# A change to a kernel

A Trainium2 kernel in raw Bass for eight cores. Each change is traced through the code before it is run; then its result is given, and at the end why.

## The inputs

From the reference program:

~~~python
D_MODEL = 2048
BATCH = 4
SEQ = 4096
DEPTH = 1
N_META = 16
ROPE_THETA = 10000.0
NORM_EPS = 1e-6
DA_HEADS = 4
DA_HEAD_DIM = 128
DA_V_DIM = 2 * DA_HEAD_DIM
DA_Q_WIDTH = DA_HEADS * 2 * DA_HEAD_DIM
DA_V_WIDTH = DA_HEADS * DA_V_DIM
Q_BLOCK = 128
RET_HEADS = 4
RET_QK_DIM = 256
RET_V_DIM = 256
RET_QK_WIDTH = RET_HEADS * RET_QK_DIM
RET_V_WIDTH = RET_HEADS * RET_V_DIM
CHUNK = 128
D_FF = 4 * D_MODEL
IN_WIDTH = 2 * DA_Q_WIDTH + DA_V_WIDTH + 2 * RET_QK_WIDTH + 2 * RET_V_WIDTH + 2 * D_MODEL
kernel_name = 'hybrid_diffattn_retention_gated_block'
def setup_inputs(seed: int = 0) -> dict:
    key = jax.random.key(seed)
    ks = jax.random.split(key, 16)
    f32 = jnp.float32
    def w(k, shape, fan_in):
        return jax.random.normal(k, shape, f32) * fan_in ** -0.5
    def gain(k, shape):
        return 1.0 + 0.02 * jax.random.normal(k, shape, f32)
    return {
        'x': jax.random.normal(ks[0], (BATCH, SEQ, D_MODEL), f32),
        'meta_tokens': jax.random.normal(ks[1], (N_META, D_MODEL), f32),
        'norm1_g': gain(ks[2], (DEPTH, D_MODEL)),
        'w_in': w(ks[3], (DEPTH, D_MODEL, IN_WIDTH), D_MODEL),
        'lam_q1': 0.1 * jax.random.normal(ks[4], (DEPTH, DA_HEAD_DIM), f32),
        'lam_k1': 0.1 * jax.random.normal(ks[5], (DEPTH, DA_HEAD_DIM), f32),
        'lam_q2': 0.1 * jax.random.normal(ks[6], (DEPTH, DA_HEAD_DIM), f32),
        'lam_k2': 0.1 * jax.random.normal(ks[7], (DEPTH, DA_HEAD_DIM), f32),
        'da_subln_g': gain(ks[8], (DEPTH, DA_V_DIM)),
        'w_pa': w(ks[9], (DEPTH, DA_V_WIDTH, D_MODEL), DA_V_WIDTH),
        'w_pr': w(ks[10], (DEPTH, RET_V_WIDTH, D_MODEL), RET_V_WIDTH),
        'w_o': w(ks[11], (DEPTH, D_MODEL, D_MODEL), D_MODEL),
        'norm2_g': gain(ks[12], (DEPTH, D_MODEL)),
        'w_up': w(ks[13], (DEPTH, D_MODEL, D_FF), D_MODEL),
        'w_down': w(ks[14], (DEPTH, D_FF, D_MODEL), D_FF),
        'normf_g': gain(ks[15], (D_MODEL,)),
    }
~~~

## The kernel

This version passes the check below. Parts that the changes do not touch are left out, as marked.

~~~python
import contextlib
import math
import numpy as np
import concourse.bass as bass
import concourse.mybir as mybir
from concourse.bass_utils import run_bass_kernel_spmd
F32 = mybir.dt.float32
BF16 = mybir.dt.bfloat16
AF = mybir.ActivationFunctionType
ALU = mybir.AluOpType
AXX = mybir.AxisListType.X
D = 2048
NOWN = 2048
# ... lines 14 to 16 left out
EPS = 1e-6
# ... lines 18 to 25 left out
C_NH = C_EP + 4
# ... lines 27 to 32 left out
SEQN = {key: n for n, key in enumerate(SEQ)}
# ... lines 34 to 36 left out
NST = 3
# ... lines 38 to 155 left out
def first_steps():
    eng, dur, need, rank, main = {}, {}, {}, {}, []
    size = {}
    def add(op, engine, length, after, prio=5, kb=0):
        eng[op], dur[op], need[op], rank[op] = engine, length, [a for a in after if a is not None], prio
        size[op] = kb
# ... lines 162 to 208 left out
        after = GATE_AFTER.get(b, ("gg", b - 3, 3, 1))
        add(("lg", b), "POOL", 1.2, [after], 1, 2048)
    last_rope = []
    def rope(br, p, hd, ti):
        n = 1.0 if ti != META else 0.35
        table = ("lr",) if ti == META else ("lt", SEQN[(br, hd, ti)])
        mm = ("d" if br == "da" else "r") + p
        for b in range(2):
            add(("rm", br, p, hd, ti, b), "DVE", 1.45 * n, [(mm, hd, ti, b), table] + last_rope[-1:], 3)
        after = [("rm", br, p, hd, ti, 0), ("rm", br, p, hd, ti, 1)]
# ... lines 219 to 274 left out
    def recurrence(hd, j):
        before = ("uu", hd, j - 1, 3) if j else ("uu", hd, META, 0)
        for cc in range(4):
# ... lines 278 to 289 left out
            rz = [("rz", (4 * hd + j - 1) // 4, (4 * hd + j - 1) % 4)] if 4 * hd + j > 0 else []
# ... lines 291 to 324 left out
    for b in range(NGB):
        for j in range(4):
            for q in range(2):
                n = 8 * b + 2 * j + q
                pe_main(("gg", b, j, q), 3.5, [("lg", b), ("lx", SEQN[("da", 3, 2 * j)])])
                prev = [("sh", (n - 2) // 8, (n - 2) // 2 % 4, (n - 2) % 2)] if n >= 2 else [("b4", 3, 3, 3), ("rz", 3, 3), ("kw",) + ROTS[-1], ("kw",) + ROTS[-2]]
                add(("sg", b, j, q), "ACT", 0.65, [("gg", b, j, q)] + prev, 4)
                prev = [("ss", (n - 4) // 8, (n - 4) // 2 % 4, (n - 4) % 2)] if n >= 4 else [("rz", 3, 3), ("kw",) + ROTS[-1], ("kw",) + ROTS[-2]]
                add(("sh", b, j, q), "DVE", 0.45, [("sg", b, j, q)] + prev, 4)
                add(("ss", b, j, q), "SP", 0.1, [("sh", b, j, q)], 1, 128)
    cum = [0.0]
    for op in main:
        cum.append(cum[-1] + dur[op])
    for hd in range(4):
        first = cum[mark[(hd, 2)]]
        if hd < 3:
            last = cum[mark[("da", hd + 1)]] - 14.0
        else:
            last = cum[mark[("ret", 4)]] + 230.0
        costs = [0.4 + width(i, g) / 512.0 for i, g in GROUPS]
        tot, acc, at = sum(costs), 0.0, 0
        for k, (i, g) in enumerate(GROUPS):
            goal = first + (last - first) * acc / tot
# ... lines 348 to 355 left out
            old = [("s3",) + divmod(bn - NST, 16), ("f4",) + divmod(bn - NST, 16)] if bn >= NST else []
            old += [("c2",) + divmod(bn - NST, 16) + (len(ATT[(bn - NST) % 16]) - 1,)] if bn >= NST else []
            for c in range(2):
                add(("qk", hd, i, g, c), "PE", 0.24 + (0.12 if g == 0 else 0.0), tiles + [main[at]], 6)
                add(("mn", hd, i, g, c), "DVE", 0.1 + 0.62 * w, [("qk", hd, i, g, c)] + old, 1)
                wr = [("tr", ohd) + GROUPS[ok]] if n >= NR else []
                add(("ex", hd, i, g, c), "ACT", 0.3 + 0.62 * w, [("mn", hd, i, g, c)] + wr + old, 1)
        av_n = 0
        for i in range(16):
# ... lines 365 to 369 left out
            for g in range(G):
# ... lines 371 to 376 left out
                add(("tr", hd, i, g), "PE", 0.26, [("c2", hd, i, g)], 1)
                add(("at", hd, i, g), "ACT", 0.15 + 0.5 * w, [("tr", hd, i, g)] + back(2, "av"), 1)
                wr = [("f4",) + divmod(bn - 2, 16)] if bn >= 2 and g == 0 else []
                add(("av", hd, i, g), "PE", 0.48, [("at", hd, i, g)] + [("vc", hd, t, 0 if t == META else 3) for t in kt_tiles(i, g)] + wr, 1)
            two = [("tt",) + divmod(bn - 2, 16)] if bn >= 2 else []
            add(("f1", hd, i), "ACT", 0.65, [("av", hd, i, g) for g in range(G)] + two, 1)
            add(("f3", hd, i), "POOL", 0.9, [("f1", hd, i)], 0)
            add(("f4", hd, i), "DVE", 0.55, [("f3", hd, i)], 1)
            add(("tt", hd, i), "PE", 0.13, [("f4", hd, i)], 2)
            o = 4 * hd + i // 4
# ... lines 387 to 394 stand in the diff
    if k in ("dk", "dq", "rk", "rq"):
        return [("rm", "da" if k[0] == "d" else "ret", k[1]) + op[1:]]
    if k == "rg":
        return [("th",) + op[1:], ("gm",) + op[1:]]
    if k == "qk":
# ... lines 400 to 402 left out
    return [({"nt": "nv", "dv": "vc", "rv": "vs", "rt": "tc", "ru": "uu", "tr": "at", "tt": "ot", "ra": "am", "rc": "rx",
              "gg": "sg"}[k],) + op[1:]]
def first_plan():
    eng, dur, need, rank, main, size = first_steps()
    left = {op: len(set(a)) for op, a in need.items()}
    users = {op: [] for op in need}
    for op, a in need.items():
        for b in set(a):
            users[b].append(op)
    seq = {op: n for n, op in enumerate(need)}
    end, free = {}, {e: 0.0 for e in ("PE", "ACT", "DVE", "POOL", "SP")}
# ... lines 414 to 417 left out
    bank, plan, dma = {}, [], 0.0
    def release(op, t):
        waiting[eng[op]].append((t, rank[op], seq[op], op))
# ... lines 421 to 432 left out
    while len(plan) < total:
        best = None
        for e in ("ACT", "DVE", "POOL", "SP"):
# ... lines 436 to 444 left out
        for x in waiting["PE"]:
            if x[3] not in mainpos or mainpos[x[3]] == nextmain:
                pc.append((max(free["PE"], x[0], 0.0 if x[3][0] == "av" else bt), x[1], x[2], x))
# ... lines 448 to 475 left out
class Waits:
# ... lines 477 to 480 left out
    def wait_ge(self, sem, value):
        if self.most.get(id(sem), 0) < value:
            self.most[id(sem)] = value
            self.flush()
            self.held = (sem, value)
# ... lines 486 to 489 left out
    def on(self, ins):
        if self.held is not None:
            ins._wait_ge(*self.held)
            self.held = None
        return ins
    def dma(self, out, in_):
        self.flush()
        return self.h.dma_start(out=out, in_=in_)
def build():
# ... lines 499 to 508 left out
    gb_d = dram("gb", [128, 3, D], F32, "ExternalInput")
# ... lines 510 to 514 left out
    w_o = dram("w_o", [8, 128, 4096], F32, "ExternalInput")
# ... lines 516 to 519 left out
    oaT_d = dram("oaT_d", [128, 8, NOWN], BF16, "Internal")
    orrT_d = dram("orrT_d", [128, 8, NOWN], BF16, "Internal")
    sig_d = dram("sig_d", [32, 4, 128, 512], BF16, "Internal")
    h1_d = dram("h1_d", [NOWN, D], F32, "Internal")
    h2_d = dram("h2_d", [NOWN, D], F32, "Internal")
    hnT_d = dram("hnT_d", [128, 16, NOWN], BF16, "Internal")
    plan, bank, _, _ = first_plan()
    with contextlib.ExitStack() as gs:
        def sem(name):
            return gs.enter_context(nc.semaphore(name))
# ... lines 530 to 532 left out
        top = {"o": base}
        def tile(name, shape, dt):
            n = int(np.prod(shape[1:])) * (4 if dt is F32 else 2)
            off = top["o"]
            top["o"] = off + (n + 31) // 32 * 32
            assert top["o"] <= nc.sbuf_usable_end, (name, top["o"])
            return nc.alloc_sbuf_tensor_at("sb_" + name, shape, dt, offset=off)
        def area(size, after=None):
# ... lines 541 to 552 left out
        negh = cst[:, C_NH:C_NH + 1]
        a_w0 = area(8192)
        a_w5 = area(8192)
        a_w1 = area(8192)
        a_kv = area(4096 + 16448 + 16896 + 8192 + 20480)
        a_lo = area(32768)
        a_hi = area(32768)
        a_xw = area(32768)
        a_att = area(10464)
        a_rm = area(1152)
        a_ret = area(5184)
        a_rq = area(4096)
# ... lines 565 to 660 left out
        s_gs = [sem("d_gsg%d" % i) for i in range(4)]
        s_mz = sem("d_mz")
        s_oat, s_ort, s_la, s_lo = sem("d_oat"), sem("d_ort"), sem("d_la"), sem("d_lo")
# ... lines 664 to 842 left out
        def act_first(h, w):
            w.wait_ge(s_cst, 16)
            for op in plan:
# ... lines 846 to 863 left out
                elif k == "vs":
# ... lines 865 to 872 left out
                    w.on(h.activation(out=rvb[rbuf(ti)][:, cc, :], in_=PS[bank[("rv", hd, ti, cc)]][:, 0:256], func=AF.Copy,
                                      scale=cst[:, zc:zc + 1])).then_inc(S["vs"], 1)
                elif k == "tc":
# ... lines 876 to 881 left out
                    dst, src = rkt[rbuf(ti)][:, :, :], pv.rearrange("p (c d) -> p c d", c=4)
                    if ti == META:
                        dst, src = rkt[rbuf(ti)][:, 0, :], pv[:, 0:256]
# ... lines 885 to 918 left out
                elif k == "ex":
# ... lines 920 to 926 left out
                    w.on(h.activation(out=pr[slot(hd, i, g)][:, c, 0:wd], in_=PS[bank[("qk", hd, i, g, c)]][:, 0:wd], func=AF.Exp,
                                      scale=-1.0, bias=mn[i % NST][:, c, g:g + 1],
# ... lines 929 to 937 left out
                elif k == "c1":
# ... lines 939 to 944 left out
                    w.on(h.activation(out=p1[gnum(hd, i, g) % 2][:, 0:wd], in_=pr[slot(hd, i, g)][:, 0, 0:wd], func=AF.Copy,
                                      scale=ab[i % NST][:, 0, g:g + 1])).then_inc(S["c1"], 1)
# ... lines 947 to 999 left out
        def dve_first(h, w):
            w.wait_ge(s_cst, 16)
            for op in plan:
# ... lines 1003 to 1026 left out
                elif k == "rm":
# ... lines 1028 to 1036 left out
                    else:
                        nq = SEQN[(br, hd, ti)]
                        w.wait_ge(s_rt[nq % 2], 16 * (nq // 2 + 1))
                        wd, cos, sin = 512, rt[nq % 2][:, 0, :], rt[nq % 2][:, 1, :]
                    mm = ("d" if br == "da" else "r") + p
# ... lines 1042 to 1044 left out
                    if br == "da" and p == "q":
                        w.on(h.scalar_tensor_tensor(out=by_cos[:, 0:wd], in0=ps, scalar=SC, in1=cos, op0=ALU.mult, op1=ALU.mult))
                        w.on(h.scalar_tensor_tensor(out=by_sin[:, 0:wd], in0=ps, scalar=SC, in1=sin, op0=ALU.mult,
                                                    op1=ALU.mult)).then_inc(S["rm"], 1)
                    else:
                        w.on(h.tensor_tensor(out=by_cos[:, 0:wd], in0=ps, in1=cos, op=ALU.mult))
                        w.on(h.tensor_tensor(out=by_sin[:, 0:wd], in0=ps, in1=sin, op=ALU.mult)).then_inc(S["rm"], 1)
                elif k == "vc":
                    _, hd, ti, cc = op
                    w.wait_ge(*done(("av", hd - 1) + last_g if hd else ("nt", 32, 1)))
# ... lines 1055 to 1057 left out
                elif k == "gm":
# ... lines 1059 to 1063 left out
                    w.on(h.scalar_tensor_tensor(out=sg[:, cc, :], in0=thb[:], scalar=1.0, in1=PS[bank[("rg", hd, ti, cc)]][:, 0:256],
                                                op0=ALU.add, op1=ALU.mult)).then_inc(S["gm"], 1)
                elif k == "am":
# ... lines 1067 to 1071 left out
                    w.on(h.tensor_tensor(out=smk[cc % 2][:], in0=PS[bank[("ra", hd, j, cc)]][:, 0:256], in1=rtab, op=ALU.mult)).then_inc(S["am"], 1)
# ... lines 1073 to 1086 left out
                elif k == "b4":
# ... lines 1088 to 1090 left out
                    w.on(h.scalar_tensor_tensor(out=onb[cc % 2][:], in0=PS[bank[("rb", hd, j, cc)]][:, 0:256], scalar=rst[cc % 2][:, 2:3],
                                                in1=sg[:, cc, :], op0=ALU.mult, op1=ALU.mult)).then_inc(S["b4"], 1)
# ... lines 1093 to 1098 left out
                elif k == "s1":
# ... lines 1100 to 1102 left out
                    w.on(h.tensor_reduce(out=sst[i % NST][:, 0:2], in_=mn[i % NST][:, :, 0:G], axis=AXX, op=ALU.min)).then_inc(S["s1"], 1)
                elif k == "s3":
# ... lines 1105 to 1118 left out
                    w.on(h.tensor_scalar(out=ab[q][:, 1, 0:G], in0=wg[q][:, 1, 0:G], scalar1=sst[q][:, 5:6], scalar2=neglam[:, 0:1],
                                         op0=ALU.mult, op1=ALU.mult)).then_inc(S["s3"], 1)
                elif k == "c2":
# ... lines 1122 to 1125 left out
                    w.on(h.scalar_tensor_tensor(out=P_[:, 0, 0:wd], in0=P_[:, 1, 0:wd], scalar=ab[i % NST][:, 1, g:g + 1],
                                                in1=p1[gnum(hd, i, g) % 2][:, 0:wd], op0=ALU.mult, op1=ALU.add)).then_inc(S["c2"], 1)
                elif k == "f4":
                    _, hd, i = op
                    w.wait_ge(*done(("f3", hd, i)))
                    w.on(h.scalar_tensor_tensor(out=oab[i % 2][:], in0=PS[KO + i % 2][:, 0:256], scalar=sst[i % NST][:, 0:1], in1=gs8,
                                                op0=ALU.mult, op1=ALU.mult)).then_inc(S["f4"], 1)
                elif k == "sh":
                    n = num[op] - 1
                    if n >= 4:
                        w.wait_ge(s_gs[n % 4], 16 * (n // 4))
# ... lines 1137 to 1143 left out
        def pool_first(h, w):
# ... lines 1145 to 1148 left out
            for op in plan:
                k = op[0]
                if k == "lw":
# ... lines 1152 to 1158 left out
                    src = w_da[hd, "kvq".index(pc)] if br == "da" else w_ret[hd, "kvqg".index(pc)]
                    w.dma(wsl[s][:, :, :].rearrange("p a c -> p (a c)"), src).then_inc(s_w[s], 16)
                elif k == "lg":
                    b = op[1]
                    w.wait_ge(*done(GATE_AFTER.get(b, ("gg", b - 3, 3, 1))))
                    w.dma(gw[b % 3][:, :, :].rearrange("p a c -> p (a c)"), w_gate[b]).then_inc(s_w[(5, 0, 1)[b % 3]], 16)
                elif k == "n3":
                    c = op[1]
                    w.wait_ge(*done(("n1", c)))
                    w.on(h.tensor_scalar(out=st4[c % NXB][:, 1:2], in0=st4[c % NXB][:, 0:1], scalar1=1.0 / D, scalar2=EPS,
                                         op0=ALU.mult, op1=ALU.add)).then_inc(S["n3"], 1)
                    w.wait_ge(S["n3"], 2 * num[op] - 1)
                    w.on(h.tensor_tensor(out=st4[c % NXB][:, 2:3], in0=st4[c % NXB][:, 1:2], in1=negh, op=ALU.pow)).then_inc(S["n3"], 1)
# ... lines 1172 to 1195 left out
                elif k == "b3":
# ... lines 1197 to 1199 left out
                    w.on(h.tensor_scalar(out=st[:, 1:2], in0=st[:, 0:1], scalar1=4.0 / 256, scalar2=cst[:, C_EP + hd:C_EP + hd + 1],
                                         op0=ALU.mult, op1=ALU.add)).then_inc(S["b3"], 1)
                    w.wait_ge(S["b3"], 2 * num[op] - 1)
                    w.on(h.tensor_tensor(out=st[:, 2:3], in0=st[:, 1:2], in1=negh, op=ALU.pow)).then_inc(S["b3"], 1)
                elif k == "f3":
# ... lines 1205 to 1210 left out
                    w.on(h.tensor_tensor(out=st[:, 0:1], in0=st[:, 7:8], in1=negh, op=ALU.pow)).then_inc(S["f3"], 1)
        def sp_first(h, w):
            w.dma(cst[:], cst_d[:, :]).then_inc(s_cst, 16)
            for op in plan:
                k = op[0]
                if k == "xl":
# ... lines 1217 to 1224 left out
                    if c == 0:
                        w.dma(g1[:], gb_d[:, 0, :]).then_inc(s_g1, 16)
# ... lines 1227 to 1260 left out
                elif k == "kw":
                    _, p, hd, ti = op
                    u = op[1:]
                    w.wait_ge(*done(("av", hd - 1) + last_g if hd else ("nt", 32, 1)))
# ... lines 1265 to 1270 left out
                elif k == "os":
                    _, hd, j = op
                    w.wait_ge(*done(("ot", hd, 4 * j + 3)))
                    w.dma(oaT_d[:, 2 * hd:2 * hd + 2, 512 * j:512 * j + 512], oat[:, :, :]).then_inc(s_oat, 16)
                elif k == "rz":
                    _, hd, j = op
                    w.wait_ge(*done(("rx", hd, j, 3)))
                    w.dma(orrT_d[:, 2 * hd:2 * hd + 2, 512 * j:512 * j + 512], ort[:, :, :]).then_inc(s_ort, 16)
                elif k == "ss":
                    _, blk, j, q = op
                    n = num[("sh", blk, j, q)] - 1
# ... lines 1282 to 1293 stand in the diff
        top["o"] = a_lo
        mlo = tile("mlo", [128, 8, NOWN], BF16)
        assert top["o"] <= a_hi
        top["o"] = a_hi
        mhi = tile("mhi", [128, 8, NOWN], BF16)
        top["o"] = a_w1
# ... lines 1300 to 1305 left out
        top["o"] = a_att
        p_m1 = [tile("pm1%d" % i, [128, 512], F32) for i in range(2)]
        p_m2 = [tile("pm2%d" % i, [128, 512], F32) for i in range(2)]
        s_pw = [sem("d_pw%d" % i) for i in range(2)]
        s_ps = [sem("d_ps%d" % i) for i in range(4)]
        s_ow = [sem("d_ow%d" % i) for i in range(4)]
        M = {k: sem("m_" + k) for k in ("pa", "pr", "m1", "m2", "mo")}
        UNITS = [(k, j, q) for k in range(8) for j in range(4) for q in range(2)]
# ... lines 1314 to 1321 stand in the diff
                    b = 2 * (u % 4) + r
                    if u >= 4:
                        w.wait_ge(M[m], u - 3)
                    else:
                        last = last_on[b]
                        for e in read_by(last) if last[0] != "av" else [("f4",) + last[1:3]]:
                            w.wait_ge(*done(e))
                    for kc in range(8):
                        ins = w.on(h.matmul(PS[b], p_w[k % 2][:, r, kc, q * 128:(q + 1) * 128], src[:, kc, j * 512:(j + 1) * 512],
                                            start=(kc == 0), stop=(kc == 7)))
                    ins.then_inc(M[name], 1)
        def dve_branch(h, w):
            w.wait_ge(*done(("tt", 3, 15)))
            w.wait_ge(s_oat, 16 * 16)
            for u in range(64):
# ... lines 1337 to 1341 left out
                w.on(h.tensor_tensor(out=p_m1[u % 2][:], in0=PS[b], in1=p_s[u % 4][:, 0, :], op=ALU.mult)).then_inc(M["m1"], 1)
                w.wait_ge(M["pr"], u + 1)
                w.on(h.tensor_tensor(out=p_m2[u % 2][:], in0=PS[b + 1], in1=p_s[u % 4][:, 1, :], op=ALU.mult)).then_inc(M["m2"], 1)
        def pool_branch(h, w):
            def weights(k):
                if k >= 2:
                    w.wait_ge(M["pr"], 8 * (k - 1))
                else:
                    w.wait_ge(*done(("gg", 14 + k, 3, 1)))
                w.dma(p_w[k % 2][:, 0, :, :].rearrange("p a c -> p (a c)"), w_pa[k]).then_inc(s_pw[k % 2], 16)
                w.dma(p_w[k % 2][:, 1, :, :].rearrange("p a c -> p (a c)"), w_pr[k]).then_inc(s_pw[k % 2], 16)
            weights(0)
            weights(1)
            for u, (k, j, q) in enumerate(UNITS):
                if j == 0 and q == 0 and 1 <= k < 7:
# ... lines 1357 to 1362 stand in the diff
                w.wait_ge(M["m1"], u + 1)
# ... lines 1364 to 1370 stand in the diff
            for u, (k, j, q) in enumerate(UNITS):
                if u >= 4:
                    w.wait_ge(M["m1"], u - 3)
                    w.wait_ge(M["m2"], u - 3)
                n = 64 + 8 * k + 2 * j + q
                w.wait_ge(s_gs[n % 4], 16 * (n // 4 + 1))
                for r in range(2):
# ... lines 1378 to 1384 stand in the diff
        o_h = [tile("oh%d" % i, [128, D], F32) for i in range(4)]
# ... lines 1386 to 1394 stand in the diff
        s_oT = [sem("d_oT%d" % i) for i in range(2)]
        O = {k: sem("o_" + k) for k in ("mm", "ad", "sq", "pw", "xn", "tr", "e0", "e1")}
        OU = [(c, nb) for nb in range(4) for c in range(4)] + [(c, nb) for c in range(4, 13) for nb in range(4)]
# ... lines 1398 to 1404 stand in the diff
                    w.wait_ge(O["e%d" % half], c)
                else:
                    w.wait_ge(M["m%d" % (half + 1)], 64)
                w.wait_ge(O["xn"], c + 1)
                pv = PS[6 + half].bitcast(BF16)
                for k in range(8):
                    kc = half * 8 + k
                    ins = w.on(h.transpose(pv[:, k * 128:(k + 1) * 128], o_n[c % 2][:, kc * 128:(kc + 1) * 128], ident))
                ins.then_inc(O["tr"], 1)
        def pe_out(h, w):
            for k, (c, nb) in enumerate(OU):
                b = k % 6
                if k >= 6:
                    w.wait_ge(O["ad"], k - 5)
                else:
                    w.wait_ge(M["m%d" % (b % 2 + 1)], 61 + b // 2)
                w.wait_ge(M["mo"], 56 + 2 * (c // 4) + 2)
                for half in range(2):
                    w.wait_ge(s_ow[nb], 32)
                    for kc in range(16):
# ... lines 1425 to 1432 stand in the diff
                w.wait_ge(O["tr"], 2 * (c - 2) + 2)
            else:
                w.wait_ge(M["mo"], 64)
            w.on(h.activation(out=o_n[c % 2][:], in_=o_h[c % 4][:], func=AF.Square, accum_out=o_s[c % 4][:, 0:1])).then_inc(O["sq"], 1)
        def act_evict(h, w, c):
            if c >= 2:
                w.wait_ge(s_oT[c % 2], 16 * (c // 2))
            w.wait_ge(O["tr"], 2 * c + 1)
            pv = PS[6].bitcast(BF16)
            w.on(h.activation(out=o_T[c % 2][:, 0:8, :], in_=pv.rearrange("p (k t) -> p k t", k=8), func=AF.Copy)).then_inc(O["e0"], 1)
# ... lines 1443 to 1447 left out
        def dve_norm(h, w, c):
            w.wait_ge(s_og, 16)
            w.wait_ge(O["pw"], 2 * c + 2)
            w.on(h.scalar_tensor_tensor(out=o_n[c % 2][:], in0=o_h[c % 4][:], scalar=o_s[c % 4][:, 2:3], in1=o_g[:], op0=ALU.mult,
                                        op1=ALU.mult)).then_inc(O["xn"], 1)
        def dve_evict(h, w, c):
            if c >= 2:
                w.wait_ge(s_oT[c % 2], 16 * (c // 2))
            elif c == 0:
                w.wait_ge(M["pa"], 64)
            w.wait_ge(O["tr"], 2 * c + 2)
            pv = PS[7].bitcast(BF16)
            w.on(h.tensor_copy(out=o_T[c % 2][:, 8:16, :], in_=pv.rearrange("p (k t) -> p k t", k=8))).then_inc(O["e1"], 1)
        def dve_out(h, w):
            for k, (c, nb) in enumerate(OU):
                w.wait_ge(s_oin[c % 4], 16 * (c // 4 + 1))
# ... lines 1464 to 1473 stand in the diff
            w.on(h.tensor_scalar(out=s[:, 1:2], in0=s[:, 0:1], scalar1=1.0 / D, scalar2=EPS, op0=ALU.mult, op1=ALU.add)).then_inc(O["pw"], 1)
            w.wait_ge(O["pw"], 2 * c + 1)
            w.on(h.tensor_tensor(out=s[:, 2:3], in0=s[:, 1:2], in1=negh, op=ALU.pow)).then_inc(O["pw"], 1)
        def pool_out(h, w):
            mlp_weights(w, 0)
            mlp_weights(w, 1)
            for c in range(16):
                pool_norm(h, w, c)
# ... lines 1482 to 1490 stand in the diff
                    w.wait_ge(s_oh[c % 4], 16 * (c // 4))
                w.dma(o_h[c % 4][:], xin[c * 128:(c + 1) * 128, :]).then_inc(s_oin[c % 4], 16)
            def put_norm(c):
                w.wait_ge(O["e0"], c + 1)
                w.wait_ge(O["e1"], c + 1)
                w.dma(hnT_d[:, :, c * 128:(c + 1) * 128], o_T[c % 2][:]).then_inc(s_oT[c % 2], 16)
# ... lines 1497 to 1526 stand in the diff
            top["o"] = a
# ... lines 1528 to 1549 stand in the diff
            L = up_banks[g]
            dn_banks.append([b for b in range(8) if b not in L] + L[2:] + L[:2])
            if g == 0:
                up_banks[1] = dn_banks[0][:6]
        def u_T(f):
            return (u_lo if f < 32 else u_hi)[:, f % 32, :]
        def mlp_weights(w, i):
            if i >= 3:
                g, b = divmod(i - 3, 64)
                if b < 32:
                    w.wait_ge(F["up"], 128 * g + 4 * (b + 1))
                else:
                    w.wait_ge(F["dn"], 8 * (32 * g + b - 31))
# ... lines 1563 to 1566 left out
            else:
                w.wait_ge(O["mm"], O_NB[2] + 1)
            b = i % 64
            w.dma(f_w[i % 3][:], w_up[b] if b < 32 else w_down[b - 32]).then_inc(s_fw[i % 3], 16)
        def mlp_inputs(w, g):
            for half in range(2):
                if g == 0:
                    w.wait_ge(O["mm"], O_NB[half] + 1)
                    for i in range(2):
                        w.wait_ge(s_oT[i], 16 * (2 * (half + 1)))
                else:
                    w.wait_ge(F["up"], 128)
                    for i in range(2):
                        w.wait_ge(s_oT[i], 16 * 8)
                t0 = 1024 * g + 512 * half
                w.dma(f_x[half][:, :, :], hnT_d[:, :, t0:t0 + 512]).then_inc(s_fx[half], 16)
        def pe_mlp(h, w):
            wi = 0
            for g in range(2):
                n = 0
                for blk in range(32):
# ... lines 1588 to 1590 left out
                    for half in range(2):
                        w.wait_ge(s_fx[half], 16 * (g + 1))
                        for q in range(2):
                            b = up_banks[g][n % 6]
                            if n >= 6:
                                w.wait_ge(F["rl"], 128 * g + n - 5)
                            elif g == 0:
                                w.wait_ge(O["ad"], 58 + n + 1)
                            else:
                                w.wait_ge(F["ad"], 24 + n + 1)
# ... lines 1601 to 1603 left out
                            ins.then_inc(F["up"], 1)
                            if g == 0 and 1 <= n <= 3:
                                pe_transposes(h, w, 12 + n)
                            n += 1
                for nb in range(4):
                    for fq in range(8):
# ... lines 1610 to 1612 left out
                        w.wait_ge(F["sq"], 128 * g + 16 * (fq + 1))
                        for m in range(8):
                            if fq == 0 and nb > 0:
                                w.wait_ge(F["ad"], 32 * g + 8 * (nb - 1) + m + 1)
                            elif fq == 0 and m >= 2:
                                w.wait_ge(F["rl"], 128 * g + 120 + m + 1)
                            elif fq == 0 and g == 0:
                                w.wait_ge(O["e%d" % m], 16)
                            elif fq == 0:
                                w.wait_ge(F["ad"], 32)
# ... lines 1623 to 1625 left out
                            ins.then_inc(F["dn"], 1)
        def act_mlp(h, w):
            for g in range(2):
                for n in range(128):
                    if g == 0 and 2 <= n <= 4:
                        act_evict(h, w, 11 + n)
                    if 128 * g + n >= 1:
                        w.wait_ge(F["sq"], 128 * g + n)
                    if g == 1 and n == 0:
                        w.wait_ge(F["ss"], 32)
                    w.wait_ge(F["up"], 128 * g + n + 1)
# ... lines 1637 to 1659 stand in the diff
                for n in range(128):
                    if g == 0 and n == 0:
                        dve_norm(h, w, 13)
                        dve_norm(h, w, 14)
                    if g == 0 and 2 <= n <= 4:
                        dve_evict(h, w, 11 + n)
                    if g == 0 and n == 64:
                        for i in range(2):
# ... lines 1668 to 1674 stand in the diff
                        w.wait_ge(F["dn"], 256)
                    w.wait_ge(F["rl"], 128 * g + n + 1)
                    half, q = n // 2 % 2, n % 2
                    w.on(h.tensor_tensor(out=u_T(n // 4 * 2 + q)[:, half * 512:half * 512 + 512], in0=f_r[:], in1=f_r[:],
                                         op=ALU.mult)).then_inc(F["sq"], 1)
                    if g == 0 and n == 0:
                        dve_norm(h, w, 15)
# ... lines 1682 to 1770 stand in the diff
                        w.wait_ge(F["ny"], m + 1)
# ... lines 1772 to 1791 stand in the diff
            pe_branch(h, w)
            pe_out(h, w)
            pe_mlp(h, w)
            w.flush()
# ... lines 1796 to 1829 left out
def _consts(half):
# ... lines 1831 to 1842 left out
    for h in range(4):
# ... lines 1844 to 1846 left out
        c[:, C_EP + h] = 4.0 * EPS * np.exp(-2.0 * lg[h] * (po + 1.0))
# ... lines 1848 to 1942 left out
~~~

## The check

Each version is built for the chip and then run in the instruction-level simulator with its race detector on. The run must end, and the outputs must be finite and agree with the reference within bounds. A version can fail by a data race, a semaphore race, a deadlock, NaN or inf, wrong values, a read of memory that it has not written, or a refusal by the build. The simulator fills memory that was never written with NaN and refuses most reads of bytes that still belong to an earlier tile.

## Change 1, to the kernel above

~~~diff
--- before.py
+++ after.py
@@ -387,8 +387,8 @@
             add(("ot", hd, i), "ACT", 0.4, [("tt", hd, i)] + ([("os",) + divmod(o - 1, 4)] if o else []), 3)
             if i % 4 == 3:
                 add(("os", hd, i // 4), "SP", 0.1, [("ot", hd, q) for q in range(i - 3, i + 1)], 1, 256)
-    add(("la",), "SP", 0.1, [("os", 3, j) for j in range(4)] + [("tt", 3, 15)], 1, 4096)
-    add(("lo",), "SP", 0.1, [("rz", 3, 3), ("os", 3, 3), ("tt", 3, 15)], 1, 4096)
+    for q in range(8):
+        add(("la", q), "SP", 0.1, [("rz", 3, 3), ("os", 3, 3), ("tt", 3, 15), ("gg", 11 + q // 2, 2 * (q % 2), 0)], 1, 1024)
     return eng, dur, need, rank, main, size
 def read_by(op):
     k = op[0]
@@ -1282,12 +1282,13 @@
                     w.wait_ge(*done(("sh", blk, j, q)))
                     w.dma(sig_d[2 * blk + q, j], gsg[n % 4][:]).then_inc(s_gs[n % 4], 16)
                 elif k == "la":
-                    w.wait_ge(s_oat, 16 * 16)
-                    w.dma(p_a[:], oaT_d[:, :, :]).then_inc(s_la, 16)
-                elif k == "lo":
+                    q = 2 * (op[1] % 4)
                     w.wait_ge(s_ort, 16 * 16)
                     w.wait_ge(s_oat, 16 * 16)
-                    w.dma(p_r[:], orrT_d[:, :, :]).then_inc(s_lo, 16)
+                    if op[1] < 4:
+                        w.dma(p_a[:, q:q + 2, :], oaT_d[:, q:q + 2, :]).then_inc(s_la, 16)
+                    else:
+                        w.dma(p_r[:, q:q + 2, :], orrT_d[:, q:q + 2, :]).then_inc(s_lo, 16)
         top["o"] = a_kv
         p_a = tile("pa", [128, 8, NOWN], BF16)
         p_r = tile("pr_", [128, 8, NOWN], BF16)
@@ -1314,8 +1315,8 @@
         def m_T(fb):
             return (mlo if fb < 8 else mhi)[:, fb % 8, :]
         def pe_branch(h, w):
-            w.wait_ge(s_la, 16)
-            w.wait_ge(s_lo, 16)
+            w.wait_ge(s_la, 16 * 4)
+            w.wait_ge(s_lo, 16 * 4)
             for u, (k, j, q) in enumerate(UNITS):
                 w.wait_ge(s_pw[k % 2], 32 * (k // 2 + 1))
                 for r, (name, src, m) in enumerate((("pa", p_a, "m1"), ("pr", p_r, "m2"))):
@@ -1357,6 +1358,10 @@
                     weights(k + 1)
                 if j == 3 and q == 0 and k < 4:
                     w.dma(o_w[k][:, :, :].rearrange("p a c -> p (a c)"), w_o[k]).then_inc(s_ow[k // 2], 16)
+                if u == 40:
+                    for i in range(4):
+                        w.wait_ge(s_gs[i], 16 * 32)
+                    w.dma(o_w[5][:, :, :].rearrange("p a c -> p (a c)"), w_o[5]).then_inc(s_ow[2], 16)
                 if u == 56:
                     w.wait_ge(M["pr"], 56)
                     w.dma(o_w[4][:, :, :].rearrange("p a c -> p (a c)"), w_o[4]).then_inc(s_ow[2], 16)
@@ -1364,7 +1369,7 @@
                 w.wait_ge(M["m2"], u + 1)
                 w.on(h.tensor_tensor(out=m_T(2 * k + q)[:, j * 512:(j + 1) * 512], in0=p_m1[u % 2][:], in1=p_m2[u % 2][:],
                                      op=ALU.add)).then_inc(M["mo"], 1)
-            for b in range(5, 8):
+            for b in range(6, 8):
                 w.dma(o_w[b][:, :, :].rearrange("p a c -> p (a c)"), w_o[b]).then_inc(s_ow[b // 2], 16)
         def sp_branch(h, w):
             w.wait_ge(*done(("gg", 13, 3, 1)))
@@ -1378,7 +1383,7 @@
                     w.dma(p_s[u % 4][:, r, :], sig_d[2 * k + q + 16 * r, j]).then_inc(s_ps[u % 4], 16)
         o_w = []
         for b in range(8):
-            top["o"] = (a_xw, a_xw + 8192, a_xw + 16384, a_xw + 24576, a_w1, a_kv, a_kv + 8192, a_kv + 16384)[b]
+            top["o"] = (a_xw, a_xw + 8192, a_xw + 16384, a_xw + 24576, a_w1, a_ret, a_kv + 8192, a_kv + 16384)[b]
             o_w.append(tile("ow%d" % b, [128, 16, 256], BF16))
         top["o"] = a_kv + 24576
         o_T = [tile("oT%d" % i, [128, 16, 128], BF16) for i in range(2)]
@@ -1386,9 +1391,8 @@
         top["o"] = a_att
         o_n = [tile("on%d" % i, [128, D], BF16) for i in range(2)]
         o_s = [tile("os%d" % i, [128, 4], F32) for i in range(4)]
-        top["o"] = a_ret
+        top["o"] = a_kv
         o_g = tile("og", [128, D], F32)
-        assert top["o"] <= a_rq + 4096
         s_og = sem("d_og")
         s_oin = [sem("d_oin%d" % i) for i in range(4)]
         s_oh = [sem("d_oh%d" % i) for i in range(4)]
@@ -1398,7 +1402,8 @@
         OU += [(c, nb) for nb in (2, 0, 1, 3) for c in range(13, 16)]
         O_LAST = {c: max(k for k, u in enumerate(OU) if u[0] == c) for c in range(16)}
         O_NB = {nb: max(k for k, u in enumerate(OU) if u[1] == nb) for nb in range(4)}
-        O_END = {k: c for c, k in O_LAST.items()}
+        O_NORM = {(13, 14, 18, 20)[c] if c < 4 else O_LAST[c] + 1: c for c in range(13)}
+        O_TR = {16 + 2 * c if c < 4 else O_LAST[c] + 3: c for c in range(13)}
         def pe_transposes(h, w, c):
             for half in range(2):
                 if c >= 1:
@@ -1425,8 +1430,8 @@
                         ins = w.on(h.matmul(PS[b][:, half * 256:(half + 1) * 256], m_T(kc)[:, c * 128:(c + 1) * 128],
                                             o_w[2 * nb + half][:, kc, :], start=(kc == 0), stop=(kc == 15)))
                 ins.then_inc(O["mm"], 1)
-                if k - 3 in O_END and O_END[k - 3] < 13:
-                    pe_transposes(h, w, O_END[k - 3])
+                if k in O_TR:
+                    pe_transposes(h, w, O_TR[k])
         def act_square(h, w, c):
             w.wait_ge(O["ad"], O_LAST[c] + 1)
             if c >= 2:
@@ -1464,10 +1469,10 @@
                 w.wait_ge(O["mm"], k + 1)
                 nsl = slice(nb * 512, (nb + 1) * 512)
                 w.on(h.tensor_tensor(out=o_h[c % 4][:, nsl], in0=PS[k % 6], in1=o_h[c % 4][:, nsl], op=ALU.add)).then_inc(O["ad"], 1)
-                if k - 4 in O_END and O_END[k - 4] < 13:
-                    dve_evict(h, w, O_END[k - 4])
-                if k - 1 in O_END and O_END[k - 1] < 13:
-                    dve_norm(h, w, O_END[k - 1])
+                if k - 1 in O_TR:
+                    dve_evict(h, w, O_TR[k - 1])
+                if k in O_NORM:
+                    dve_norm(h, w, O_NORM[k])
         def pool_norm(h, w, c):
             s = o_s[c % 4]
             w.wait_ge(O["sq"], c + 1)
@@ -1482,9 +1487,6 @@
                 if c == 12:
                     mlp_weights(w, 2)
         def sp_out(h, w):
-            for i in range(4):
-                w.wait_ge(s_gs[i], 16 * 32)
-            w.dma(o_g[:], gb_d[:, 1, :]).then_inc(s_og, 16)
             def rows(c):
                 if c >= 4:
                     w.wait_ge(O["xn"], c - 3)
@@ -1497,30 +1499,30 @@
             w.wait_ge(M["pr"], 64)
             for c in range(4):
                 rows(c)
+            w.dma(o_g[:], gb_d[:, 1, :]).then_inc(s_og, 16)
             for c in range(16):
+                if c == 13:
+                    mlp_inputs(w, 0)
                 w.wait_ge(O["ad"], O_LAST[c] + 1)
                 w.dma(h1_d[c * 128:(c + 1) * 128, :], o_h[c % 4][:]).then_inc(s_oh[c % 4], 16)
                 if 4 <= c + 3 < 16 and c >= 1:
                     rows(c + 3)
                 if 1 <= c <= 13:
                     put_norm(c - 1)
-                if c == 13:
-                    mlp_inputs(w, 0)
             for c in range(13, 16):
                 put_norm(c)
         top["o"] = a_xw
         f_x = [tile("fx%d" % i, [128, 16, 512], BF16) for i in range(2)]
-        top["o"] = a_xw
-        f_row1 = [tile("fr%d" % i, [128, D], F32) for i in range(4)]
-        top["o"] = a_att
-        f_row1.append(tile("fr4", [128, D], F32))
         top["o"] = a_lo
         u_lo = tile("ulo", [128, 32, 1024], BF16)
         assert top["o"] <= a_xw
+        top["o"] = a_lo
+        f_row1 = [tile("fr%d" % i, [128, D], F32) for i in range(8)]
         top["o"] = a_kv
         u_hi = tile("uhi", [128, 32, 1024], BF16)
         assert top["o"] <= a_lo
-        top["o"] = a_kv + 49152
+        top["o"] = a_kv + 40960
+        f_g0 = tile("fg0", [128, D], F32)
         f_row0 = [tile("fq%d" % i, [128, D], F32) for i in range(2)]
         f_w = []
         for a in (a_w5, a_w0, a_w1):
@@ -1528,22 +1530,22 @@
             f_w.append(tile("fw%d" % len(f_w), [128, 4096], BF16))
         top["o"] = a_att
         f_p = [tile("fp%d" % i, [128, 512], F32) for i in range(4)]
+        top["o"] = a_ret
+        f_p += [tile("fp%d" % i, [128, 512], F32) for i in range(4, 8)]
+        top["o"] = a_ret
+        f_g1 = tile("fg1", [128, D], F32)
         top["o"] = a_att + 8192 + 64 * 4
         f_r = tile("frl", [128, 512], F32)
         f_s = tile("fs", [128, 2, 8, 8], F32)
         assert top["o"] <= a_ret
-        top["o"] = a_ret
-        f_g = tile("fg", [128, D], F32)
         s_fw = [sem("d_fw%d" % i) for i in range(3)]
         s_fx = [sem("d_fx%d" % i) for i in range(2)]
-        s_fp = [sem("d_fp%d" % i) for i in range(4)]
-        s_fo = [sem("d_fo%d" % i) for i in range(4)]
+        s_fp = [sem("d_fp%d" % i) for i in range(8)]
+        s_fo = [sem("d_fo%d" % i) for i in range(8)]
         s_fg = sem("d_fg")
         s_r0 = [sem("d_fr0%d" % i) for i in range(2)]
         s_y0 = [sem("d_fy0%d" % i) for i in range(2)]
-        s_r1 = [sem("d_fr1%d" % i) for i in range(5)]
-        s_y1 = [sem("d_fy1%d" % i) for i in range(5)]
-        F = {k: sem("f_" + k) for k in ("up", "rl", "sq", "dn", "ad", "ss", "nt", "np", "ny")}
+        F = {k: sem("f_" + k) for k in ("up", "rl", "sq", "dn", "ad", "ss", "nt", "np", "ny", "pm", "na", "nq")}
         up_banks = [[4, 5, 0, 1, 2, 3], None]
         dn_banks = []
         for g in range(2):
@@ -1637,23 +1639,29 @@
                     w.on(h.activation(out=f_r[:], in_=PS[up_banks[g][n % 6]], func=AF.Relu)).then_inc(F["rl"], 1)
                 for nb in range(4):
                     for m in range(8):
-                        src = f_row1[m % 5][:, 1536:2048] if g == 1 and nb == 3 else f_p[(8 * nb + m) % 4][:]
+                        last = g == 1 and nb == 3
+                        src = f_row1[m][:, 1536:2048] if last else f_p[m][:]
                         w.wait_ge(F["sq"], 128 * (g + 1))
                         k = 32 * g + 8 * nb + m
                         if k:
                             w.wait_ge(F["ss"], k)
                         w.wait_ge(F["ad"], k + 1)
                         w.on(h.activation(out=f_r[:], in_=src, func=AF.Square, accum_out=f_s[:, g, m, nb:nb + 1])).then_inc(F["ss"], 1)
-        def dve_stats(h, w, g, m):
-            w.wait_ge(F["ss"], 32 * g + 24 + m + 1)
-            w.on(h.tensor_reduce(out=f_s[:, g, m, 4:5], in_=f_s[:, g, m, 0:4], axis=AXX, op=ALU.add)).then_inc(F["nt"], 1)
+                        if last and m >= 1:
+                            act_scale(h, w, m - 1)
+            act_scale(h, w, 7)
+        def act_scale(h, w, m):
+            w.wait_ge(F["pm"], m + 1)
+            w.wait_ge(F["np"], 2 * (8 + m) + 2)
+            w.on(h.activation(out=f_row1[m][:, 0:1024], in_=f_row1[m][:, 0:1024], func=AF.Copy,
+                              scale=f_s[:, 1, m, 6:7])).then_inc(F["na"], 1)
         def dve_rows(h, w, g, m):
-            row = f_row0[m % 2] if g == 0 else f_row1[m % 5]
+            row, gf, lo = (f_row0[m % 2], f_g0, 0) if g == 0 else (f_row1[m], f_g1, 1536)
             if g == 0:
                 w.wait_ge(s_r0[m % 2], 16 * (m // 2 + 1))
-            w.wait_ge(s_fg, 16)
+                w.wait_ge(s_fg, 16)
             w.wait_ge(F["np"], 2 * (8 * g + m) + 2)
-            w.on(h.scalar_tensor_tensor(out=row[:], in0=row[:], scalar=f_s[:, g, m, 6:7], in1=f_g[:], op0=ALU.mult,
+            w.on(h.scalar_tensor_tensor(out=row[:, lo:], in0=row[:, lo:], scalar=f_s[:, g, m, 6:7], in1=gf[:, lo:], op0=ALU.mult,
                                         op1=ALU.mult)).then_inc(F["ny"], 1)
         def dve_mlp(h, w):
             for g in range(2):
@@ -1668,7 +1676,7 @@
                             w.wait_ge(s_oT[i], 16 * 8)
                         for i in range(4):
                             w.wait_ge(s_oh[i], 16 * 4)
-                    if g == 1 and n == 112:
+                    if g == 1 and n == 80:
                         for i in range(2):
                             w.wait_ge(s_y0[i], 16 * 4)
                     if n == 0 and g == 1:
@@ -1682,89 +1690,90 @@
                     if g == 1 and n % 8 == 7 and n < 64:
                         dve_rows(h, w, 0, n // 8)
                 for nb in range(4):
+                    last = g == 1 and nb == 3
+                    if last:
+                        w.wait_ge(F["ss"], 56)
+                        w.on(h.tensor_reduce(out=f_s[:, 1, :, 4], in_=f_s[:, 1, :, 0:3], axis=AXX, op=ALU.add)).then_inc(F["nt"], 1)
+                        w.wait_ge(F["nt"], 9)
+                        w.on(h.tensor_scalar(out=f_s[:, 1, :, 4], in0=f_s[:, 1, :, 4], scalar1=D * EPS, scalar2=None,
+                                             op0=ALU.add)).then_inc(F["nt"], 1)
+                        w.wait_ge(s_fg, 32)
+                        for m in range(8):
+                            w.wait_ge(s_fp[m], 16 * 9)
+                            w.on(h.tensor_tensor(out=f_row1[m][:, 0:1536], in0=f_row1[m][:, 0:1536], in1=f_g1[:, 0:1536],
+                                                 op=ALU.mult)).then_inc(F["pm"], 1)
                     for m in range(8):
-                        k = 8 * nb + m
-                        if g == 1 and nb == 3:
-                            buf = f_row1[m % 5][:, 1536:2048]
-                            w.wait_ge(s_r1[m % 5], 32 * (m // 5 + 1))
-                        else:
-                            buf = f_p[k % 4][:]
-                            w.wait_ge(s_fp[k % 4], 16 * ((32 * g + k) // 4 + 1))
+                        buf = f_row1[m][:, 1536:2048] if last else f_p[m][:]
+                        w.wait_ge(s_fp[m], 16 * (9 if last else 4 * g + nb + 1))
                         w.wait_ge(F["dn"], 8 * (32 * g + 8 * nb + 7) + m + 1)
                         w.on(h.tensor_tensor(out=buf, in0=PS[dn_banks[g][m]], in1=buf, op=ALU.add)).then_inc(F["ad"], 1)
-                        if nb == 3 and m >= 1:
-                            dve_stats(h, w, g, m - 1)
-                            if g == 1 and m >= 3:
-                                dve_rows(h, w, 1, m - 3)
-                dve_stats(h, w, g, 7)
-                if g == 1:
-                    for m in range(5, 8):
-                        dve_rows(h, w, 1, m)
+                        if last and m >= 1:
+                            dve_rows(h, w, 1, m - 1)
+                if g == 0:
+                    w.wait_ge(F["ss"], 32)
+                    for m in range(8):
+                        w.on(h.tensor_reduce(out=f_s[:, g, m, 4:5], in_=f_s[:, g, m, 0:4], axis=AXX, op=ALU.add)).then_inc(F["nt"], 1)
+                else:
+                    dve_rows(h, w, 1, 7)
         def pool_mlp(h, w):
             for i in range(3, 128):
                 if i == 67:
                     for m in range(8):
-                        pool_root(h, w, 0, m)
+                        s = f_s[:, 0, m, :]
+                        w.wait_ge(F["nt"], m + 1)
+                        w.on(h.tensor_scalar(out=s[:, 5:6], in0=s[:, 4:5], scalar1=1.0 / D, scalar2=EPS, op0=ALU.mult,
+                                             op1=ALU.add)).then_inc(F["np"], 1)
+                        w.wait_ge(F["np"], 2 * m + 1)
+                        w.on(h.tensor_tensor(out=s[:, 6:7], in0=s[:, 5:6], in1=negh, op=ALU.pow)).then_inc(F["np"], 1)
                 mlp_weights(w, i)
+            w.wait_ge(F["nt"], 10)
             for m in range(8):
-                pool_root(h, w, 1, m)
-        def pool_root(h, w, g, m):
-            n = 8 * g + m
-            w.wait_ge(F["nt"], n + 1)
-            w.on(h.tensor_scalar(out=f_s[:, g, m, 5:6], in0=f_s[:, g, m, 4:5], scalar1=1.0 / D, scalar2=EPS, op0=ALU.mult,
-                                 op1=ALU.add)).then_inc(F["np"], 1)
-            w.wait_ge(F["np"], 2 * n + 1)
-            w.on(h.tensor_tensor(out=f_s[:, g, m, 6:7], in0=f_s[:, g, m, 5:6], in1=negh, op=ALU.pow)).then_inc(F["np"], 1)
+                s = f_s[:, 1, m, :]
+                w.wait_ge(F["ss"], 56 + m + 1)
+                w.on(h.tensor_scalar(out=s[:, 5:6], in0=s[:, 3:4], scalar1=s[:, 4:5], scalar2=1.0 / D, op0=ALU.add,
+                                     op1=ALU.mult)).then_inc(F["np"], 1)
+                w.wait_ge(F["np"], 2 * (8 + m) + 1)
+                w.on(h.tensor_tensor(out=s[:, 6:7], in0=s[:, 5:6], in1=negh, op=ALU.pow)).then_inc(F["np"], 1)
+                w.wait_ge(F["pm"], m + 1)
+                w.wait_ge(F["np"], 2 * (8 + m) + 2)
+                w.on(h.tensor_scalar(out=f_row1[m][:, 1024:1536], in0=f_row1[m][:, 1024:1536], scalar1=s[:, 6:7], scalar2=None,
+                                     op0=ALU.mult)).then_inc(F["nq"], 1)
         def sp_mlp(h, w):
-            w.wait_ge(O["xn"], 16)
-            w.dma(f_g[:], gb_d[:, 2, :]).then_inc(s_fg, 16)
-            w.wait_ge(O["tr"], 32)
+            for i in range(2):
+                w.wait_ge(s_oT[i], 16 * 8)
+            w.wait_ge(O["mm"], 64)
             for i in range(4):
                 w.wait_ge(s_oh[i], 16 * 4)
-            def load_piece(g, k):
-                nb, m = divmod(k, 8)
-                n = 32 * g + k
-                if n >= 4:
-                    w.wait_ge(s_fo[k % 4], 16 * (n // 4))
-                r = (8 * g + m) * 128
-                w.dma(f_p[k % 4][:], h1_d[r:r + 128, nb * 512:nb * 512 + 512]).then_inc(s_fp[k % 4], 16)
-            def store_piece(g, k):
-                nb, m = divmod(k, 8)
-                n = 32 * g + k
-                w.wait_ge(F["ad"], n + 1)
-                w.wait_ge(F["ss"], n + 1)
-                r = (8 * g + m) * 128
-                w.dma(h2_d[r:r + 128, nb * 512:nb * 512 + 512], f_p[k % 4][:]).then_inc(s_fo[k % 4], 16)
+            def load_pieces(g, nb):
+                n = 4 * g + nb
+                for m in range(8):
+                    if n:
+                        w.wait_ge(s_fo[m], 16 * n)
+                    r = (8 * g + m) * 128
+                    w.dma(f_p[m][:], h1_d[r:r + 128, nb * 512:nb * 512 + 512]).then_inc(s_fp[m], 16)
+            def store_pieces(g, nb):
+                n = 4 * g + nb
+                for m in range(8):
+                    w.wait_ge(F["ad"], 8 * n + m + 1)
+                    w.wait_ge(F["ss"], 8 * n + m + 1)
+                    r = (8 * g + m) * 128
+                    w.dma(h2_d[r:r + 128, nb * 512:nb * 512 + 512], f_p[m][:]).then_inc(s_fo[m], 16)
             def row0(m):
                 if m >= 2:
                     w.wait_ge(s_y0[m % 2], 16 * (m // 2))
-                else:
+                w.dma(f_row0[m % 2][:], h2_d[m * 128:m * 128 + 128, :]).then_inc(s_r0[m % 2], 16)
+            load_pieces(0, 0)
+            mlp_inputs(w, 1)
+            for g in range(2):
+                for nb in range(4 if g == 0 else 3):
+                    store_pieces(g, nb)
+                    if 4 * g + nb < 6:
+                        load_pieces((4 * g + nb + 1) // 4, (nb + 1) % 4)
+                if g == 0:
                     w.wait_ge(F["dn"], 256)
-                w.dma(f_row0[m % 2][:], h2_d[m * 128:m * 128 + 128, :]).then_inc(s_r0[m % 2], 16)
-            def row1(m):
-                if m >= 5:
-                    w.wait_ge(s_y1[m % 5], 16)
-                elif m == 4:
-                    for i in range(4):
-                        w.wait_ge(s_fo[i], 16 * 14)
-                else:
-                    w.wait_ge(F["up"], 256)
-                r = (8 + m) * 128
-                w.dma(f_row1[m % 5][:, 0:1536], h2_d[r:r + 128, 0:1536]).then_inc(s_r1[m % 5], 16)
-                w.dma(f_row1[m % 5][:, 1536:2048], h1_d[r:r + 128, 1536:2048]).then_inc(s_r1[m % 5], 16)
-            for g in range(2):
-                npc = 32 if g == 0 else 24
-                for k in range(4):
-                    load_piece(g, k)
-                for k in range(npc):
-                    if g == 0 and k == 0:
-                        mlp_inputs(w, 1)
-                    store_piece(g, k)
-                    if k >= 1 and k + 3 < npc:
-                        load_piece(g, k + 3)
-                for i in range(4):
-                    w.wait_ge(s_fo[i], 16 * (8 if g == 0 else 14))
-                if g == 0:
+                    w.dma(f_g0[:], gb_d[:, 2, :]).then_inc(s_fg, 16)
+                    for m in range(8):
+                        w.wait_ge(s_fo[m], 16 * 4)
                     row0(0)
                     row0(1)
                     for m in range(8):
@@ -1772,20 +1781,24 @@
                         w.dma(y[m * 128:m * 128 + 128, :], f_row0[m % 2][:]).then_inc(s_y0[m % 2], 16)
                         if m + 2 < 8:
                             row0(m + 2)
-            for m in range(5):
-                row1(m)
             for m in range(8):
+                w.wait_ge(s_fo[m], 16 * 7)
+            w.dma(f_g1[:], gb_d[:, 2, :]).then_inc(s_fg, 16)
+            w.wait_ge(F["dn"], 8 * (32 + 24 + 4))
+            for m in range(8):
+                r = (8 + m) * 128
+                w.dma(f_row1[m][:, 0:1536], h2_d[r:r + 128, 0:1536]).then_inc(s_fp[m], 16)
+                w.dma(f_row1[m][:, 1536:2048], h1_d[r:r + 128, 1536:2048]).then_inc(s_fp[m], 16)
+            for m in range(8):
+                w.wait_ge(F["na"], m + 1)
+                w.wait_ge(F["nq"], m + 1)
                 w.wait_ge(F["ny"], 8 + m + 1)
                 r = (8 + m) * 128
-                w.dma(y[r:r + 128, :], f_row1[m % 5][:]).then_inc(s_y1[m % 5], 16)
-                if m + 5 < 8:
-                    row1(m + 5)
-            for i in range(5):
-                w.wait_ge(s_y1[i], 32 if i < 3 else 16)
+                w.dma(y[r:r + 128, :], f_row1[m][:]).then_inc(s_fo[m], 16)
+            for m in range(8):
+                w.wait_ge(s_fo[m], 16 * 8)
             for i in range(2):
                 w.wait_ge(s_y0[i], 16 * 4)
-            for i in range(4):
-                w.wait_ge(s_fo[i], 16 * 14)
         def pe_program(h):
             w = Waits(h)
             pe_first(h, w)
~~~

### Trace

1. Hunks in order.
 - Plan: `("la",)` and `("lo",)` become eight `("la", q)` on SP, tied also to `gg` steps.
 - `sp_first`: `p_a`, `p_r` loaded in quarters; `s_la`, `s_lo` reach 64.
 - `pe_branch`: waits become `16 * 4`.
 - `pool_branch`: `o_w[5]` loads at `u == 40` after `s_gs`; the tail loop starts at 6.
 - Addresses: `o_w[5]` moves to `a_ret`, `o_g` to `a_kv`.
 - `O_END` is replaced by the dictionaries `O_NORM` and `O_TR`; `pe_out` and `dve_out` key on them.
 - `sp_out`: `o_g` load after `rows`, `mlp_inputs(w, 0)` earlier in c = 13.
 - Tail: `f_row1` eight rows at `a_lo`, `f_g0` in `a_kv`, `f_g1` and `f_p[4..7]` at `a_ret`; semaphores `s_fp`, `s_fo` of eight, new `pm`, `na`, `nq`; the final norm is shared among ACT, DVE and Pool.

2. Quarter loads. For op[1] = 0..3, `q = 2 * (op[1] % 4)` gives 0, 2, 4, 6 into `p_a`; 4..7 give the same slices of `p_r`. Each of `s_la`, `s_lo` gets four increments of 16, and PE waits for 64, the full sum. Does any quarter read `oaT_d` early? Each waits for `s_oat` and `s_ort` at 256, which is 16 stores of 16. Closed by those two waits.

3. `o_w[5]` at `a_ret`, 16 × 256 × 2 = 8192 bytes; `a_ret` plus `a_rq` is 5184 + 4096 = 9280 if adjacent, as the removed `o_g` assert relied on. The removed `o_g` was the same size at the same address and was loaded after the same four `s_gs` waits of 512. Those waits now stand before the `o_w[5]` load. Pool has also waited for `m1` and `m2` of earlier units, and `dve_branch` begins after all first-phase DVE work in queue order. The layout of some first-phase tiles there is left out. No fault is visible.
 `s_ow[2]` takes `o_w[5]` and `o_w[4]`, total 32, and the reader waits for 32, so both must land.

4. `o_g` at `a_kv` covers the first 8192 bytes of `p_a`. SP loads it after `w.wait_ge(M["pr"], 64)`; the last `pr` matmul follows the last `pa` matmul on PE, and the Trainium skill's TensorE page states that matmuls finish in program order. `o_w[6]` begins at `a_kv + 8192`, so they are disjoint. Closed.

5. Chunk schedule. `OU` starts with 16 entries in nb-major order over c = 0..3, so `O_LAST` for c = 0..3 is 12, 13, 14, 15. Then c = 4..12 take four entries each: c = 4 holds k = 16..19, c = 5 holds 20..23, and c = 12 holds 48..51. The final 12 entries bring the total to 64. So `O_LAST[4]` = 19, `O_LAST[5]` = 23, `O_LAST[12]` = 51.

6. `O_NORM = {(13, 14, 18, 20)[c] if c < 4 else O_LAST[c] + 1: c for c in range(13)}`. By hand: c = 0 gives 13, c = 1 gives 14, c = 2 gives 18, c = 3 gives 20, c = 4 gives 19 + 1 = 20, c = 5 gives 24. Are keys distinct? No: 20 is written for c = 3 and then again for c = 4. A Python dictionary keeps the later value, so `O_NORM[20]` is 4 and chunk 3 has no entry.

7. `O_TR = {16 + 2 * c if c < 4 else O_LAST[c] + 3: c ...}`. c = 0..3 give 16, 18, 20, 22; c = 4 gives 19 + 3 = 22. The same collision: `O_TR[22]` is 4, and chunk 3 is never transposed or evicted by DVE. The remaining keys 26, 30, ..., 54 are distinct.

8. Could another call supply chunk 3? `dve_norm` is otherwise called only for 13, 14 and 15 in the MLP part; `pe_transposes` is otherwise called with 12 + n for n = 1..3. None is chunk 3. The old `O_END` had the unique keys of `O_LAST`, so it served every chunk.

9. Run through it. DVE at k = 13, 14, 18 issues `dve_norm` for chunks 0, 1, 2: `xn` = 3. At k = 20 it can issue chunk 4 only, so `xn` = 4 at most. PE at k = 16, 18, 20 transposes chunks 0, 1, 2, and `tr` reaches 6. After the k = 22 matmul PE calls `pe_transposes(h, w, 4)`.
 For half 0 it waits for `O["e0"]` ≥ 4, then `w.wait_ge(O["xn"], c + 1)`, which is 5.

10. Can `e0` reach 4? The fourth ACT eviction in chunk order is chunk 3, with `w.wait_ge(O["tr"], 2 * c + 1)` = 7. The count is 6 until PE passes its own wait. The order of ACT calls is left out, but any eviction of chunk 3 or later needs at least 7, so `e0` stops at 3.
 Can `xn` reach 5? The next norm is chunk 5 at DVE k = 24, which sits behind `w.wait_ge(O["mm"], k + 1)` for k = 23, needing 24. PE has given 23. DVE therefore stops at k = 23. Both conditions are closed to PE, and PE waits for ever.

11. Does a race come before that? `rows(7)` waits for `xn` ≥ 4, which chunk 4's norm can satisfy. It overwrites `o_h[3]`, whose last chunk 3 readers are the Square on ACT and the h1 store. Pool's `pw` for chunk 4 follows chunk 3's `sq` in queue order, and `rows` also waits on `s_oh`. The missing norm never reads it. `dve_norm` of chunk 4 reads `o_h[0]` after `pw` 10. No race is seen on this path.

12. Tail, briefly. `f_row1` overwrites `u_lo` (8 × 8192 = 65536 bytes) after `dn` ≥ 8 × 60 = 480; that is 256 + 192 + 32, the end of fq 0..3 in the last nb, which covers f = 0..31. Closed.
 `s_fp[m]` gets 7 pieces plus 2 row parts, and the wait is 16 × 9. `s_fo[m]` gets 7, then 8. `f_g0` starts 40960 bytes into `u_hi`, f = 52, first rewritten at n = 104; the `s_y0` wait at n = 80 precedes it.
 `s_fg` gets its second load after `ny` counts that needed the first. `nt` totals 8 + 2 = 10, as Pool waits. These close, and execution does not reach them.

13. `mlp_inputs(w, 0)` at c = 13: it needs `O["mm"]` of 58 and 61; `rows(15)` was issued at c = 12 and does not lag. It closes by itself, but it too lies past the stop.

14. Weighing: the two dictionary collisions at 20 and 22 depend on no schedule. Chunk 3 loses its norm and its transposes, and PE at k = 22 waits for `e0` 4 and `xn` 5, which need PE to proceed. The forecast is a hang in the output projection, with no earlier fault found.

Verdict before the run: it deadlocks (chance of passing: 2 in 100).

### Result

The version deadlocked.

~~~text
DeadlockException: Deadlock detected!
simulate(): machine quiescent with 19 timeline(s) still parked — deadlock:
  core 0 I-19197: parked on SemWait { wait: SyncWait { sync_type: semaphore, id: 211, ant_name: Some("o_e0"), wait_mode: sem_ge_imm, wait_value: Some(4), wait_reg: None }, receive_overhead_ns: 12 }
  core 0 I-31740: parked on SemWait { wait: SyncWait { sync_type: semaphore, id: 210, ant_name: Some("o_tr"), wait_mode: sem_ge_imm, wait_value: Some(7), wait_reg: None }, receive_overhead_ns: 8 }
  core 0 I-35961: parked on SemWait { wait: SyncWait { sync_type: semaphore, id: 205, ant_name: Some("o_mm"), wait_mode: sem_ge_imm, wait_value: Some(24), wait_reg: None }, receive_overhead_ns: 7 }
  core 0 I-37361: parked on SemWait { wait: SyncWait { sync_type: semaphore, id: 207, ant_name: Some("o_sq"), wait_mode: sem_ge_imm, wait_value: Some(6), wait_reg: None }, receive_overhead_ns: 35 }
[cut]
~~~

## Trying a fix

Steps 6 to 10 found it. `o_e0` 4 is PE's wait from step 9, `o_tr` 7 ACT's eviction of chunk 3, `o_mm` 24 DVE's stop at k = 23; `o_sq` 6 is Pool behind ACT. The message is cut. Chunk 3 needs its own keys before chunk 4's.

~~~diff
--- before.py
+++ after.py
@@ -1403,6 +1403,7 @@
         O_LAST = {c: max(k for k, u in enumerate(OU) if u[0] == c) for c in range(16)}
         O_NB = {nb: max(k for k, u in enumerate(OU) if u[1] == nb) for nb in range(4)}
-        O_NORM = {(13, 14, 18, 20)[c] if c < 4 else O_LAST[c] + 1: c for c in range(13)}
-        O_TR = {16 + 2 * c if c < 4 else O_LAST[c] + 3: c for c in range(13)}
+        O_NORM = {(13, 14, 18, 19)[c] if c < 4 else O_LAST[c] + 1: c for c in range(13)}
+        O_TR = {(16, 18, 20, 21)[c] if c < 4 else O_LAST[c] + 3: c for c in range(13)}
+        assert len(O_NORM) == 13 and len(O_TR) == 13
         def pe_transposes(h, w, c):
             for half in range(2):
~~~

Chunk 3 gets its norm at 19 and its transposes at 21, chunk 4 keeps 20 and 22. Norm 3 needs `tr` 4, given at PE k = 18; PE at 21 needs `e1` 3 from DVE's eviction after add 21, and at 22 `e1` 4 after add 22. No wait is circular. The risk is the tail, never yet run: its shared norm, its overlays, and likely the ACT order, which is left out. The counts recomputed there close, so passing is expected. Chance of passing: 84 in 100.

The patched version passed the check.

The run confirms that distinct keys end the deadlock and that the changed final norm passes in the simulator; the patched version was not run on a chip. The patch cures the fault and adds no wait. It gives up only one step of delay for chunk 3: norm at 19 and transposes at 21, not 20 and 22. That Pool stood behind ACT, and the ACT order, rest on left-out lines. The new `assert` was not tested alone.

## Why change 1 failed

A Python dictionary keeps the later value of a repeated key. That is a rule of the language; the repeated keys, 20 and 22, come from the printed formulas. Before the change, `O_END` inverted `O_LAST`, whose values are distinct, so every chunk kept its entry. A chip would hang too: the engines' instructions contain an unsatisfiable set of semaphore waits, which the Trainium skill's page on hangs lists as a cause.

The trace in hindsight. Steps 6 and 7 decided it, and they hold, as do the stops predicted in steps 9 and 10. Step 10 left the order of ACT calls open, as those lines are left out; the message shows where ACT stopped. Step 3 rested in part on left-out first-phase tiles. That address and the tail of step 12 were not touched by the repair, and the patched version keeps both, so the simulator found no fault there; no chip run shows it.

To carry over. When a change computes the keys of a dictionary that schedules work, list the keys and check that every item that must be served still has its entry. Look first where two formulas for the keys join.
